# A change to a kernel

A Trainium2 kernel in Tile. Each change is traced through the code before it is run; then its result is given, and at the end why.

## The inputs

From the reference program:

~~~python
D_MODEL = 2048
BATCH = 1
SEQ = 256
DEPTH = 1
S5_WIDTH = D_MODEL // 4
S5_GROUP = 16
S5_GROUPS = S5_WIDTH // S5_GROUP
S5_STATE = 64
LRU_WIDTH = 3 * D_MODEL // 4
LRU_HEADS = 12
LRU_HEAD_DIM = LRU_WIDTH // LRU_HEADS
CONV_WIDTH = 4
LRU_C = 8.0
IN_COLS = S5_WIDTH + 2 * LRU_WIDTH + 2 * D_MODEL
MOE_GROUPS = 4
EXPERTS_PER_GROUP = 8
N_EXPERTS = MOE_GROUPS * EXPERTS_PER_GROUP
TOP_K = 2
EXPERT_FF = D_MODEL // 8
NORM_EPS = 1e-6
kernel_name = 'hybrid_s5_rglru_hmoe_block'
~~~

The reference program's inputs, by name, type and shape:

~~~text
x: float32 [1, 256, 2048]
norm_mix_w: float32 [1, 2048]
w_in: float32 [1, 2048, 7680]
b_gate: float32 [1, 4096]
s5_lam_re: float32 [1, 32, 64]
s5_lam_im: float32 [1, 32, 64]
s5_log_step: float32 [1, 32]
s5_b_re: float32 [1, 32, 64, 16]
s5_b_im: float32 [1, 32, 64, 16]
s5_c_re: float32 [1, 32, 16, 64]
s5_c_im: float32 [1, 32, 16, 64]
s5_d: float32 [1, 512]
s5_w_glu: float32 [1, 512, 512]
s5_b_glu: float32 [1, 512]
lru_conv_w: float32 [1, 4, 1536]
lru_conv_b: float32 [1, 1536]
lru_w_a: float32 [1, 12, 128, 128]
lru_b_a: float32 [1, 1536]
lru_w_x: float32 [1, 12, 128, 128]
lru_b_x: float32 [1, 1536]
lru_lambda: float32 [1, 1536]
w_proj_s5: float32 [1, 512, 2048]
w_proj_lru: float32 [1, 1536, 2048]
w_out: float32 [1, 2048, 2048]
norm_ffn_w: float32 [1, 2048]
w_router_group: float32 [1, 2048, 4]
b_router_group: float32 [1, 4]
w_router_expert: float32 [1, 2048, 32]
b_router_expert: float32 [1, 32]
w_e_gate: float32 [1, 32, 2048, 256]
w_e_up: float32 [1, 32, 2048, 256]
w_e_down: float32 [1, 32, 256, 2048]
norm_final_w: float32 [2048]
~~~

## The kernel

This version passes the check below. Parts that the changes do not touch are left out, as marked.

~~~python
import math
from contextlib import ExitStack
import concourse.bass as bass
import concourse.tile as tile
from concourse import mybir
from concourse.masks import make_identity
from concourse._compat import with_exitstack
F32 = mybir.dt.float32
F32R = mybir.dt.float32r
I32 = mybir.dt.int32
AF = mybir.ActivationFunctionType
ALU = mybir.AluOpType
AX = mybir.AxisListType
PSUM = bass.MemoryType.PSUM
DRAM = bass.MemoryType.DRAM
P = 128
T = 256
D = 2048
KD = 16
HEADS = 12
# ... lines 21 to 25 left out
C_NMIX, C_BGATE, C_S5D, C_BGLU, C_CONVW, C_CONVB, C_BA, C_BX, C_LAM, C_NFFN, C_LRE, C_LIM, C_LST, C_END = (
    0, 16, 48, 52, 56, 104, 116, 128, 140, 152, 168, 184, 200, 216)
@with_exitstack
def block_kernel(
    ctx: ExitStack,
    tc: tile.TileContext,
    x: bass.AP,
    prm_d: bass.AP,
    s5bc_d: bass.AP,
    wr_d: bass.AP,
    br_d: bass.AP,
    wfin_d: bass.AP,
    w_in: bass.AP,
    w_ax: bass.AP,
    w_glu: bass.AP,
    w_ps5: bass.AP,
    w_plru: bass.AP,
    w_out: bass.AP,
    w_exp: bass.AP,
    out: bass.AP,
):
    nc = tc.nc
    V, A, G, PE = nc.vector, nc.scalar, nc.gpsimd, nc.tensor
    AHEAD = 4000
    const = ctx.enter_context(tc.tile_pool(name="const", bufs=1))
    units = ctx.enter_context(tc.tile_pool(name="units", bufs=1))
    psum = ctx.enter_context(tc.tile_pool(name="psum", bufs=1, space=PSUM))
    dram = ctx.enter_context(tc.tile_pool(name="dram", bufs=1, space=DRAM))
    x1_d = dram.tile([T, D], F32, name="x1_d")
    uid = [0]
    def nm(s):
        uid[0] += 1
        return f"{s}_{uid[0]}"
    def acc_bank():
        return psum.tile([P, 512], F32, tag="acc", bufs=4, name=nm("acc"))
    def mid_bank():
        return psum.tile([P, 512], F32, tag="mid", bufs=2, name=nm("mid"))
    def aux_bank():
        return psum.tile([P, 512], F32, tag="aux", bufs=2, name=nm("aux"))
    ident = const.tile([P, P], F32, name="ident")
    make_identity(nc, ident)
# ... lines 67 to 71 left out
    def split(src, n, pool=units):
        hi = pool.tile([P, 1024], F32R, tag="whi", bufs=4, name=nm("whi"))
        lo = pool.tile([P, 1024], F32R, tag="wlo", bufs=4, name=nm("wlo"))
        with tc.high_priority(AHEAD):
            A.activation(hi[:, :n], src, AF.Copy)
            V.tensor_tensor(lo[:, :n], src, hi[:, :n].bitcast(F32), op=ALU.subtract)
        return hi, lo
    def mm3(ps, whi, wlo, ahi, alo, first, last):
        PE.matmul(ps, whi, ahi, start=first, stop=False)
        PE.matmul(ps, whi, alo, start=False, stop=False)
        PE.matmul(ps, wlo, ahi, start=False, stop=last)
    def mm3w(ps, ahi, alo, whi, wlo, first, last):
        PE.matmul(ps, ahi, whi, start=first, stop=False)
        PE.matmul(ps, alo, whi, start=False, stop=False)
        PE.matmul(ps, ahi, wlo, start=False, stop=last)
    def rsqrt_small(pool, v, n, tag):
        r = pool.tile([P, n], F32, name=nm(tag))
        t = pool.tile([P, n], F32, name=nm(tag))
        G.tensor_tensor(r, v, mhalf[:, :n], op=ALU.pow)
        V.tensor_tensor(t, r, r, op=ALU.mult)
        V.tensor_tensor(t, t, v, op=ALU.mult)
        V.tensor_scalar(t, t, -0.5, 1.5, op0=ALU.mult, op1=ALU.add)
        V.tensor_tensor(r, r, t, op=ALU.mult)
        return r
    left = ExitStack()
    right = ExitStack()
    brp = left.enter_context(tc.tile_pool(name="brp", bufs=1, reuse_waits="tile"))
    mraw = left.enter_context(tc.tile_pool(name="mraw", bufs=1, reuse_waits="tile"))
    hp = right.enter_context(tc.tile_pool(name="hp", bufs=1, side="right", reuse_waits="tile"))
    tb_ = right.enter_context(tc.tile_pool(name="tb_", bufs=1, side="right", reuse_waits="tile"))
    br_hi = brp.tile([P, KD, T], F32R, name="br_hi")
    br_lo = brp.tile([P, KD, T], F32R, name="br_lo")
    hT_hi = hp.tile([P, KD, T], F32R, name="hT_hi")
    hT_lo = hp.tile([P, KD, T], F32R, name="hT_lo")
    part = hp.tile([P, KD, T], F32, name="part")
    def load_unit(src, n):
        raw = mraw.tile([P, 2048], F32, tag="raw", bufs=3, name=nm("raw"))
        with tc.high_priority(AHEAD):
            nc.sync.dma_start(raw[:, :n], src)
        return raw
    with tc.tile_pool(name="xp", bufs=1, side="right", reuse_waits="tile") as xp:
        xt = xp.tile([P, 2, D], F32, name="xt")
        sq = xp.tile([P, D], F32, name="sq")
# ... lines 115 to 119 left out
        for h in range(2):
            A.activation(sq, xt[:, h, :], AF.Square, accum_out=ss[:, h:h + 1])
            vv = xp.tile([P, 1], F32, name=nm("vv"))
            V.tensor_scalar(vv, ss[:, h:h + 1], 1.0 / D, EPS, op0=ALU.mult, op1=ALU.add)
            r = rsqrt_small(xp, vv, 1, "rs")
            V.tensor_scalar(xt[:, h, :], xt[:, h, :], r, None, op0=ALU.mult)
        for k2 in range(KD // 2):
            ps = acc_bank()
            for kk in range(2):
                k = 2 * k2 + kk
                for h in range(2):
                    PE.transpose(ps[:, kk * T + h * P: kk * T + (h + 1) * P], xt[:, h, k * P:(k + 1) * P], ident)
                src = ps[:, kk * T:(kk + 1) * T]
                A.activation(hT_hi[:, k, :], src, AF.Copy, scale=col(C_NMIX, k))
                V.scalar_tensor_tensor(hT_lo[:, k, :], src, col(C_NMIX, k), hT_hi[:, k, :].bitcast(F32),
                                       op0=ALU.mult, op1=ALU.subtract)
    wks = ExitStack()
    wk = wks.enter_context(tc.tile_pool(name="wk", bufs=1, side="right", reuse_waits="tile"))
    half_b = tb_.tile([P, C_LAM - C_BGATE], F32, name="half_b")
    V.tensor_scalar(half_b, prm[:, C_BGATE:C_LAM], 0.5, None, op0=ALU.mult)
    def hcol(c, i=0):
        c = c - C_BGATE
        return half_b[:, c + i:c + i + 1]
    def exp_parts(z, n, tag):
# ... lines 144 to 146 left out
        V.tensor_scalar(kf, zc, math.log2(math.e), MAGIC, op0=ALU.mult, op1=ALU.add)
        V.tensor_scalar(kf, kf, MAGIC, None, op0=ALU.subtract)
# ... lines 149 to 154 left out
        V.tensor_scalar(ei, kf, 127.0, None, op0=ALU.add)
        V.tensor_scalar(eo, ei, 23, None, op0=ALU.logical_shift_left)
# ... lines 157 to 163 left out
    V.scalar_tensor_tensor(ex, q0, 1.0, E0, op0=ALU.add, op1=ALU.mult)
# ... lines 165 to 169 left out
    V.tensor_scalar(lw, ey, 2.0, None, op0=ALU.add)
    V.reciprocal(lw, lw)
    V.tensor_tensor(lw, lw, ey, op=ALU.mult)
    V.tensor_tensor(lw2, lw, lw, op=ALU.mult)
# ... lines 174 to 176 left out
    V.scalar_tensor_tensor(sp, sp, 2.0, lw, op0=ALU.add, op1=ALU.mult)
    nl = wk.tile([P, 12], F32, name="nl")
    V.tensor_scalar(nl, prm[:, C_LAM:C_LAM + 12], -1.0, 0.0, op0=ALU.mult, op1=ALU.max)
    V.tensor_tensor(sp, sp, nl, op=ALU.add)
    sp2 = tb_.tile([P, 12], F32, name="sp2")
    sp4n = tb_.tile([P, 12], F32, name="sp4n")
    V.tensor_scalar(sp2, sp, 2.0, None, op0=ALU.mult)
# ... lines 184 to 187 left out
    V.tensor_tensor(zr, lre, step, op=ALU.mult)
    V.tensor_tensor(th, lim, step, op=ALU.mult)
    E1, q1 = exp_parts(zr, 16, "e1")
    rho, rm1 = tb_.tile([P, 16], F32, name="rho"), t16("rm1")
    V.scalar_tensor_tensor(rho, q1, 1.0, E1, op0=ALU.add, op1=ALU.mult)
    V.tensor_tensor(rm1, q1, E1, op=ALU.mult)
# ... lines 194 to 196 left out
    V.tensor_scalar(kt, kt, MAGIC, None, op0=ALU.subtract)
# ... lines 198 to 200 left out
    V.tensor_scalar(hx, hx, 0.5, None, op0=ALU.mult)
    V.tensor_tensor(y2, hx, hx, op=ALU.mult)
# ... lines 203 to 208 left out
    V.scalar_tensor_tensor(sn, sn, 1.0, hx, op0=ALU.add, op1=ALU.mult)
    V.tensor_scalar(cs, cs, 1.0, None, op0=ALU.add)
# ... lines 211 to 217 left out
    V.tensor_tensor(omc, sn, sn, op=ALU.mult)
    V.tensor_scalar(omc, omc, 2.0, None, op0=ALU.mult)
    V.tensor_scalar(loc_c[:, :, 1], omc, -1.0, 1.0, op0=ALU.mult, op1=ALU.add)
    V.scalar_tensor_tensor(loc_s[:, :, 1], sn, 2.0, cs, op0=ALU.mult, op1=ALU.mult)
    V.tensor_tensor(nre, rho, omc, op=ALU.mult)
    V.tensor_tensor(nre, rm1, nre, op=ALU.subtract)
    V.tensor_tensor(nim, rho, loc_s[:, :, 1], op=ALU.mult)
    V.tensor_tensor(den, lre, lre, op=ALU.mult)
    V.tensor_tensor(ta, lim, lim, op=ALU.mult)
    V.tensor_tensor(den, den, ta, op=ALU.add)
    V.reciprocal(den, den)
    V.tensor_tensor(ta, nre, lre, op=ALU.mult)
    V.tensor_tensor(tb, nim, lim, op=ALU.mult)
    V.tensor_tensor(ta, ta, tb, op=ALU.add)
    V.tensor_tensor(cre, ta, den, op=ALU.mult)
    V.tensor_tensor(ta, nim, lre, op=ALU.mult)
    V.tensor_tensor(tb, nre, lim, op=ALU.mult)
    V.tensor_tensor(ta, ta, tb, op=ALU.subtract)
    V.tensor_tensor(cim, ta, den, op=ALU.mult)
    bt = tb_.tile([P, 4, 2, P], F32, name="bt")
    cp = tb_.tile([P, 16, 2, 32], F32, name="cp")
    if True:
# ... lines 240 to 242 left out
        G.memset(bpad, 0.0)
        G.memset(cp, 0.0)
        b1 = wk.tile([P, 16, 16], F32, name="b1")
        b2 = wk.tile([P, 16, 16], F32, name="b2")
        creb = cre[:, :, None].to_broadcast([P, 16, 16])
        cimb = cim[:, :, None].to_broadcast([P, 16, 16])
        for ri in range(2):
            V.tensor_tensor(b1, s5bc[:, ri], creb, op=ALU.mult)
            V.tensor_tensor(b2, s5bc[:, 1 - ri], cimb, op=ALU.mult)
            for j in range(2):
                pr = slice(64 * j, 64 * j + 64)
                V.tensor_tensor(bpad[pr, ri, :, 16 * j:16 * j + 16], b1[pr], b2[pr],
                                op=ALU.subtract if ri == 0 else ALU.add)
                V.tensor_scalar(cp[pr, :, ri, 16 * j:16 * j + 16], s5bc[pr, 2 + ri],
                                1.0 if ri == 0 else -1.0, None, op0=ALU.mult)
        for c in range(4):
            ps = aux_bank()
            for ri in range(2):
                PE.transpose(ps[:, ri * P:(ri + 1) * P],
                             bpad[:, ri, 4 * c:4 * c + 4, :].rearrange("p s i -> p (s i)"), ident)
            A.activation(bt[:, c], ps[:, :2 * P].rearrange("p (r n) -> p r n", r=2), AF.Copy)
    pt1 = wk.tile([P, 16, 8], F32, name="pt1")
    pt2 = wk.tile([P, 16, 8], F32, name="pt2")
    def powers(tc_, ts_):
# ... lines 267 to 269 left out
        while n < 16:
            bc = tc_[:, :, n:n + 1].to_broadcast([P, 16, n])
            bs = ts_[:, :, n:n + 1].to_broadcast([P, 16, n])
            ac, as_ = tc_[:, :, 1:n + 1], ts_[:, :, 1:n + 1]
            oc, os_ = tc_[:, :, n + 1:2 * n + 1], ts_[:, :, n + 1:2 * n + 1]
            p1, p2 = pt1[:, :, :n], pt2[:, :, :n]
            V.tensor_tensor(p1, ac, bc, op=ALU.mult)
            V.tensor_tensor(p2, as_, bs, op=ALU.mult)
            V.tensor_tensor(oc, p1, p2, op=ALU.subtract)
            V.tensor_tensor(p1, ac, bs, op=ALU.mult)
            V.tensor_tensor(p2, as_, bc, op=ALU.mult)
# ... lines 281 to 287 left out
    V.tensor_tensor(rho16, rho, rho, op=ALU.mult)
    for _ in range(3):
        V.tensor_tensor(rho16, rho16, rho16, op=ALU.mult)
    d_loc = tb_.tile([P, 16, 16], F32, name="d_loc")
    d_blk = tb_.tile([P, 16, 16], F32, name="d_blk")
    V.tensor_copy(d_loc, rho[:, :, None].to_broadcast([P, 16, 16]))
    V.tensor_copy(d_blk, rho16[:, :, None].to_broadcast([P, 16, 16]))
    V.memset(d_loc[:, :, 0], 0.0)
    V.memset(d_blk[:, :, 0], 0.0)
    wks.close()
    mps = ExitStack()
    mp = mps.enter_context(tc.tile_pool(name="mp", bufs=1, side="right", reuse_waits="tile"))
    def in_unit(u):
        raw = load_unit(w_in[u], 2048)
        ps = acc_bank()[:, :T]
        for hf in range(2):
            hi, lo = split(raw[:, hf * 1024:(hf + 1) * 1024], 1024)
            for kk in range(8):
                k = hf * 8 + kk
                cs_ = slice(kk * P, (kk + 1) * P)
                mm3(ps, hi[:, cs_], lo[:, cs_], hT_hi[:, k, :], hT_lo[:, k, :], k == 0, k == KD - 1)
        return ps
    uT = tb_.tile([P, 4, T], F32, name="uT")
    def s5_chunk(c):
        yps[c] = aux_bank()
        SB = 2
        for sb in range(4 // SB):
            bz = mp.tile([P, 2, SB, T], F32, tag="bz", bufs=2, name=nm("bz"))
            gz = mp.tile([P, 2, SB, T], F32, tag="gz", bufs=2, name=nm("gz"))
            s0 = 4 * c + sb * SB
            for i in range(SB):
                s = s0 + i
                q = s % 4
                rows = slice(32 * q, 32 * q + 32)
                ps = mid_bank()
                for ri in range(2):
                    PE.matmul(ps[:, ri * T:(ri + 1) * T], bt[rows, c, ri, :], uT[rows, c, :], start=True, stop=True,
                              tile_position=(32 * q, 0))
                p3 = ps.rearrange("p (r j t) -> p r j t", r=2, t=16)
                lc = loc_c[:, s, None, 0:16].to_broadcast([P, 16, 16])
                ls = loc_s[:, s, None, 0:16].to_broadcast([P, 16, 16])
                tt = mp.tile([P, 2, T], F32, tag="st", bufs=3, name=nm("st"))
# ... lines 330 to 336 left out
                V.tensor_tensor(bz[:, 1, i, :], bz[:, 1, i, :], tt[:, 1], op=ALU.subtract)
            d3 = mp.tile([P, SB * T], F32, tag="d3", bufs=2, name=nm("d3"))
            A.activation(d3.rearrange("p (s j t) -> p s j t", s=SB, t=16),
                         d_loc[:, s0:s0 + SB, None, :].to_broadcast([P, SB, 16, 16]), AF.Copy)
# ... lines 341 to 344 left out
                    V.tensor_tensor_scan(gz[:, ri].rearrange("p s t -> p (s t)"), d3,
                                         bz[:, ri].rearrange("p s t -> p (s t)"), 0.0, op0=ALU.mult, op1=ALU.add)
            scan()
            w = lambda: mp.tile([P, SB, 16], F32, tag="cw", bufs=8, name=nm("cw"))
            bc, bs = blk_c[:, s0:s0 + SB, 0:16], blk_s[:, s0:s0 + SB, 0:16]
            gr, gi = gz4[:, 0, :, :, 15], gz4[:, 1, :, :, 15]
            t1, t2, yr, yi, vr, vi = w(), w(), w(), w(), w(), w()
            V.tensor_tensor(yr, gr, bc, op=ALU.mult)
            V.tensor_tensor(t1, gi, bs, op=ALU.mult)
            V.tensor_tensor(yi, gi, bc, op=ALU.mult)
            V.tensor_tensor(t2, gr, bs, op=ALU.mult)
            V.tensor_tensor(yr, yr, t1, op=ALU.add)
            V.tensor_tensor(yi, yi, t2, op=ALU.subtract)
            fl = lambda t: t.rearrange("p s j -> p (s j)")
            db = fl(d_blk[:, s0:s0 + SB, :])
            V.tensor_tensor_scan(fl(vr), db, fl(yr), 0.0, op0=ALU.mult, op1=ALU.add)
            V.tensor_tensor_scan(fl(vi), db, fl(yi), 0.0, op0=ALU.mult, op1=ALU.add)
            bc, bs = blk_c[:, s0:s0 + SB, 1:16], blk_s[:, s0:s0 + SB, 1:16]
            v_r, v_i = vr[:, :, 0:15], vi[:, :, 0:15]
            t1, t2, yr, yi = w(), w(), w(), w()
            t1, t2, yr, yi = t1[:, :, 0:15], t2[:, :, 0:15], yr[:, :, 0:15], yi[:, :, 0:15]
            V.tensor_tensor(yr, v_r, bc, op=ALU.mult)
            V.tensor_tensor(t1, v_i, bs, op=ALU.mult)
            V.tensor_tensor(yi, v_i, bc, op=ALU.mult)
            V.tensor_tensor(t2, v_r, bs, op=ALU.mult)
            V.tensor_tensor(yr, yr, t1, op=ALU.subtract)
            V.tensor_tensor(yi, yi, t2, op=ALU.add)
            rb = rho[:, s0:s0 + SB, None].to_broadcast([P, SB, 15])
            V.tensor_tensor(yr, yr, rb, op=ALU.mult)
            V.tensor_tensor(yi, yi, rb, op=ALU.mult)
            V.tensor_tensor(bz4[:, 0, :, 1:16, 0], bz4[:, 0, :, 1:16, 0], yr, op=ALU.add)
            V.tensor_tensor(bz4[:, 1, :, 1:16, 0], bz4[:, 1, :, 1:16, 0], yi, op=ALU.add)
            scan()
            lc = loc_c[:, s0:s0 + SB, None, 0:16].to_broadcast([P, SB, 16, 16])
            ls = loc_s[:, s0:s0 + SB, None, 0:16].to_broadcast([P, SB, 16, 16])
            tr = mp.tile([P, SB, T], F32, tag="st", bufs=3, name=nm("so"))
            ti = mp.tile([P, SB, T], F32, tag="st", bufs=3, name=nm("so"))
            V.tensor_tensor(tr.rearrange("p s (j t) -> p s j t", t=16), gz4[:, 1], ls, op=ALU.mult)
            V.tensor_tensor(ti.rearrange("p s (j t) -> p s j t", t=16), gz4[:, 0], ls, op=ALU.mult)
            V.tensor_tensor(bz4[:, 0], gz4[:, 0], lc, op=ALU.mult)
            V.tensor_tensor(bz4[:, 1], gz4[:, 1], lc, op=ALU.mult)
            V.tensor_tensor(bz[:, 0], bz[:, 0], tr, op=ALU.subtract)
            V.tensor_tensor(bz[:, 1], bz[:, 1], ti, op=ALU.add)
            for i in range(SB):
                s = s0 + i
                q = s % 4
                for ri in range(2):
                    PE.matmul(yps[c][32 * q:32 * q + 32, :T], cp[:, s, ri, :], bz[:, ri, i, :],
                              start=(ri == 0), stop=(ri == 1), tile_position=(0, 32 * q))
        V.scalar_tensor_tensor(uT[:, c, :], uT[:, c, :], col(C_S5D, c), yps[c][:, :T], op0=ALU.mult, op1=ALU.add)
    yps = {}
    for c in range(4):
        ps = in_unit(c)
        with tc.high_priority(AHEAD):
            A.activation(uT[:, c, :], ps, AF.Copy)
    s5_chunk(0)
    for h in range(HEADS):
        ps = in_unit(16 + h)
# ... lines 403 to 410 stand in the diff
            for k in range(3):
                n = T - 3 + k
                V.scalar_tensor_tensor(xc[:, 3 - k:], ps_in[:, :n], col(C_CONVW, 12 * k + h), xc[:, 3 - k:],
                                       op0=ALU.mult, op1=ALU.add)
        xh, xl = lt("xh", dt=F32R), lt("xl", dt=F32R)
        A.activation(xh, xc, AF.Copy)
        V.tensor_tensor(xl, xc, xh.bitcast(F32), op=ALU.subtract)
        ps = mid_bank()
        for w in range(2):
            cs_ = slice(off + w * P, off + (w + 1) * P)
            mm3(ps[:, w * T:(w + 1) * T], whi[:, cs_], wlo[:, cs_], xh, xl, True, True)
        tr, ti = lt("tr", bufs=3), lt("ti", bufs=3)
        A.activation(tr, ps[:, :T], AF.Tanh, bias=hcol(C_BA, h), scale=0.5)
        A.activation(ti, ps[:, T:], AF.Tanh, bias=hcol(C_BX, h), scale=0.5)
        p_, a_ = lt("p", bufs=3), lt("a", bufs=3)
        A.activation(p_, tr, AF.Tanh, bias=sp2[:, h:h + 1], scale=sp2[:, h:h + 1])
# ... lines 427 to 433 stand in the diff
        A.activation(p_, p_, AF.Sqrt, scale=0.25)
        A.activation(a_, t_, AF.Copy, bias=1.0)
        V.scalar_tensor_tensor(p_, t_, 2.0, p_, op0=ALU.add, op1=ALU.mult)
        V.memset(p_[:, 0:1], 0.5)
        V.scalar_tensor_tensor(ti, ti, 1.0, xc, op0=ALU.add, op1=ALU.mult)
        V.tensor_tensor(ti, ti, p_, op=ALU.mult)
        V.tensor_tensor_scan(tr, a_, ti, 0.0, op0=ALU.mult, op1=ALU.add)
        V.tensor_tensor(tr, tr, part[:, 4 + h, :], op=ALU.mult)
        A.activation(br_hi[:, 4 + h, :], tr, AF.Copy)
        V.tensor_tensor(br_lo[:, 4 + h, :], tr, br_hi[:, 4 + h, :].bitcast(F32), op=ALU.subtract)
    def gate_lru(d):
        ps = in_unit(44 + d)
        with tc.high_priority(AHEAD):
            A.activation(part[:, d, :], ps, AF.Tanh, bias=hcol(C_BGATE, 16 + d), scale=0.5)
    for h4 in range(3):
        wax = None
        for i2 in range(2):
            st = []
            for i in (2 * i2, 2 * i2 + 1):
                ps = in_unit(4 + 4 * h4 + i)
                if wax is None:
                    raw = load_unit(w_ax[h4], 1024)
                    wax = split(raw[:, :1024], 1024)
                st.append(lru_head(4 * h4 + i, ps, *wax, 256 * i))
# ... lines 458 to 463 stand in the diff
    s5_chunk(3)
    for d in range(KD):
        raw = load_unit(w_plru[d], 1536)
        ps = acc_bank()[:, :T]
        for hf in range(2):
            hi, lo = split(raw[:, hf * 768:(hf + 1) * 768], 768)
            for kk in range(6):
                k = hf * 6 + kk
# ... lines 472 to 477 stand in the diff
    A.activation(y_hi, uT, AF.Copy)
    V.tensor_tensor(y_lo, uT, y_hi.bitcast(F32), op=ALU.subtract)
    raw = load_unit(w_glu, 2048)
    for hf in range(2):
        hi, lo = split(raw[:, hf * 1024:(hf + 1) * 1024], 1024)
        for oo in range(2):
            o = 2 * hf + oo
            ps = acc_bank()[:, :T]
            for k in range(4):
                cs_ = slice((oo * 4 + k) * P, (oo * 4 + k + 1) * P)
                mm3(ps, hi[:, cs_], lo[:, cs_], y_hi[:, k, :], y_lo[:, k, :], k == 0, k == 3)
            tg = hp.tile([P, T], F32, tag="tg", bufs=2, name=nm("tg"))
            A.activation(tg, ps, AF.Tanh, bias=hcol(C_BGLU, o), scale=0.5)
# ... lines 491 to 505 stand in the diff
            for dd in range(2):
                d = 4 * d4 + 2 * hf + dd
                ps = acc_bank()[:, :T]
# ... lines 509 to 579 stand in the diff
    G.affine_select(tri, ones, pattern=[[1, P]], compare_op=ALU.is_gt, fill=0.0, base=0, channel_multiplier=-1)
    val = mo.tile([P, 2, 10], F32, name="val")
    for h in range(2):
        G.iota(val[:, h, 0:1], [[1, 1]], base=1 + h * P, channel_multiplier=1, allow_small_or_imprecise_dtypes=True)
    ssum = mo.tile([P, 2], F32, name="ssum")
    V.tensor_reduce(ssum, ss1, axis=AX.X, op=ALU.add)
# ... lines 586 to 600 stand in the diff
        m = mo.tile([P, 2], F32, name=nm(tag + "m"))
        V.tensor_reduce(m, src, axis=AX.X, op=ALU.max)
        eq = mo.tile([P, 2, n], F32, name=nm(tag + "e"))
        V.tensor_tensor(eq, src, bc(m, n), op=ALU.is_equal)
        io = iota[:, None, :].to_broadcast([P, 2, n])
# ... lines 606 to 614 stand in the diff
    pps = aux_bank()
# ... lines 616 to 686 stand in the diff
                    k = 4 * k4 + kk
                    PE.transpose(pt[:, kk * P:(kk + 1) * P], xg[g][:, k * P:(k + 1) * P], ident)
                wv = prm[:, C_NFFN + 4 * k4:C_NFFN + 4 * k4 + 4, None].to_broadcast([P, 4, P])
                xw = mo.tile([P, 4, P], F32, tag="xw", bufs=2, name=nm("xw"))
                V.tensor_tensor(xw, pt.rearrange("p (k s) -> p k s", k=4), wv, op=ALU.mult)
                ks = slice(4 * k4, 4 * k4 + 4)
                A.activation(xgh[g][:, ks, :], xw, AF.Copy)
                V.tensor_tensor(xgl[g][:, ks, :], xw, xgh[g][:, ks, :].bitcast(F32), op=ALU.subtract)
        acts = {}
        def gate_up(e, mid=None):
# ... lines 697 to 703 stand in the diff
                        k = 8 * pt_ + 2 * qq + kk
                        cs_ = slice(kk * 512, (kk + 1) * 512)
# ... lines 706 to 714 stand in the diff
        def turn_act(e):
# ... lines 716 to 723 stand in the diff
        og = {}
        def down(e):
            g, j = e // 8, e % 8
# ... lines 727 to 733 stand in the diff
                fs = slice(f * P, (f + 1) * P)
                for nn in range(2):
                    cs_ = slice(nn * 512, (nn + 1) * 512)
                    mm3w(og[g][2 * n2 + nn], ah[:, fs], al[:, fs], hi[:, cs_], lo[:, cs_],
                         j == 0 and f == 0, j == 7 and f == 1)
        def finish(g):
            st = mo.tile([P, 4], F32, tag="st4", bufs=2, name=nm("st4"))
            for nb in range(4):
                ns = slice(nb * 512, (nb + 1) * 512)
                V.tensor_tensor(xg[g][:, ns], og[g][nb], xg[g][:, ns], op=ALU.add)
                A.activation(og[g][nb], xg[g][:, ns], AF.Square, accum_out=st[:, nb:nb + 1])
            s1 = mo.tile([P, 1], F32, tag="s1", bufs=2, name=nm("s1"))
# ... lines 746 to 757 stand in the diff
                gate_up(e, (lambda: turn_act(e - 1)) if e else None)
                if e % 8 == 6 and e < 24:
                    turn(e // 8 + 1)
            else:
                turn_act(e - 1)
            if e:
                down(e - 1)
                if e % 8 == 0:
                    finish(e // 8 - 1)
    moe_pass(0)
    big = nc.values_load(cnti[0:1, 0:1], min_val=0, max_val=T)
    with tc.If(big > P):
        moe_pass(1)
def _layout(i):
    import numpy as np
    c = np.ascontiguousarray
    def cols(a):
        return np.asarray(a).reshape(-1, P).T
    def st(a):
        return np.asarray(a).reshape(16, 2, 64).transpose(1, 2, 0).reshape(P, 16)
    a = {k: np.asarray(v) for k, v in i.items()}
    prm = np.concatenate([
        cols(a["norm_mix_w"][0]), cols(a["b_gate"][0]), cols(a["s5_d"][0]), cols(a["s5_b_glu"][0]),
        cols(a["lru_conv_w"][0]), cols(a["lru_conv_b"][0]), cols(a["lru_b_a"][0]), cols(a["lru_b_x"][0]),
        cols(a["lru_lambda"][0]), cols(a["norm_ffn_w"][0]),
        st(a["s5_lam_re"][0]), st(a["s5_lam_im"][0]),
        st(np.broadcast_to(a["s5_log_step"][0][:, None], (32, 64))),
    ], axis=1)
    bre, bim = (a[n][0].reshape(16, 2, 64, 16).transpose(1, 2, 0, 3).reshape(P, 256) for n in ("s5_b_re", "s5_b_im"))
    cre, cim = (a[n][0].reshape(16, 2, 16, 64).transpose(1, 3, 0, 2).reshape(P, 256) for n in ("s5_c_re", "s5_c_im"))
    s5bc = np.concatenate([bre, bim, cre, cim], axis=1).reshape(P, 4, 16, 16)
    wr = np.concatenate([a["w_router_group"][0], a["w_router_expert"][0]], axis=1)
    wr = wr.reshape(KD, P, 36).transpose(1, 0, 2)
    br = np.concatenate([a["b_router_group"][0], a["b_router_expert"][0]])[None, :]
    w_in = a["w_in"][0].reshape(KD, P, 60, P).transpose(2, 1, 0, 3).reshape(60, P, 2048)
    w_ax = np.stack([a["lru_w_a"][0], a["lru_w_x"][0]], axis=1)
    w_ax = w_ax.reshape(3, 4, 2, P, P).transpose(0, 3, 1, 2, 4).reshape(3, P, 1024)
    w_glu = a["s5_w_glu"][0].reshape(4, P, 4, P).transpose(1, 2, 0, 3).reshape(P, 2048)
    w_ps5 = a["w_proj_s5"][0].reshape(4, P, 4, 4, P).transpose(2, 1, 3, 0, 4).reshape(4, P, 2048)
    w_plru = a["w_proj_lru"][0].reshape(HEADS, P, KD, P).transpose(2, 1, 0, 3).reshape(KD, P, 1536)
    w_out = a["w_out"][0].reshape(4, 4, P, 4, 512).transpose(3, 0, 2, 1, 4).reshape(4, 4, P, 2048)
    gu = np.concatenate([a["w_e_gate"][0], a["w_e_up"][0]], axis=2)
    gu = gu.reshape(32, KD, P, 512).transpose(0, 2, 1, 3).reshape(32, P, KD * 512)
    dn = a["w_e_down"][0].reshape(32, 2, P, D).transpose(0, 2, 1, 3).reshape(32, P, 2 * D)
    w_exp = np.concatenate([gu, dn], axis=2)
    arrays = [a["x"][0], prm, s5bc, wr, br, a["norm_final_w"][None, :], w_in, w_ax, w_glu, w_ps5, w_plru, w_out, w_exp]
    return [c(v) for v in arrays]
_NAMES = ["x", "prm", "s5bc", "wr", "br", "wfin", "w_in", "w_ax", "w_glu", "w_ps5", "w_plru", "w_out", "w_exp"]
def build(nc, laid):
    args = [nc.dram_tensor(f"in_{n}_dram", v.shape, mybir.dt.from_np(v.dtype), kind="ExternalInput").ap()
            for n, v in zip(_NAMES, laid)]
    args.append(nc.dram_tensor("out_0_dram", (T, D), F32, kind="ExternalOutput").ap())
    with tile.TileContext(nc, schedule_with_timeline_sim=True) as tc:
        block_kernel(tc, *args)
def kernel(**inputs):
    import concourse.bacc as _bacc
    from concourse.bass_utils import run_bass_kernel_spmd as _run
# ... lines 815 to 818 left out
    return r.results[0]["out_0_dram"].reshape(1, T, D)
~~~

## The check

Each version is built for the chip and then run in the instruction-level simulator with its race detector on. The run must end, and the outputs must be finite and agree with the reference within bounds. A version can fail by a data race, a semaphore race, a deadlock, NaN or inf, wrong values, a read of memory that it has not written, or a refusal by the build. The simulator fills memory that was never written with NaN and refuses most reads of bytes that still belong to an earlier tile. Tile gives a tile its slot at its first write; tiles of one tag take their slots in the order in which the code first writes them, while other ready work may be reordered; a deadlock over slots is found when the kernel is built.

## Change 1, to the kernel above

~~~diff
--- before.py
+++ after.py
@@ -403,8 +403,10 @@
         with tc.high_priority(AHEAD):
             A.activation(part[:, 4 + h, :], ps, AF.Gelu_apprx_tanh)
     s5_chunk(1)
+    lps_ = ExitStack()
+    lp = lps_.enter_context(tc.tile_pool(name="lp", bufs=1, reuse_waits="tile"))
     def lru_head(h, ps_in, whi, wlo, off):
-        lt = lambda tag, n=T, dt=F32, bufs=1: mp.tile([P, n], dt, tag=tag, bufs=bufs, name=nm(tag))
+        lt = lambda tag, n=T, dt=F32, bufs=1: lp.tile([P, n], dt, tag=tag, bufs=bufs, name=nm(tag))
         xc = lt("xc", bufs=3)
         with tc.high_priority(AHEAD):
             A.activation(xc, ps_in, AF.Identity, bias=col(C_CONVB, h), scale=col(C_CONVW, 36 + h))
@@ -427,7 +429,7 @@
         A.activation(a_, tr, AF.Exp, bias=sp4n[:, h:h + 1], scale=sp4n[:, h:h + 1])
         return ti, tr, p_, a_, xc
     def lru_tail(h, ti, tr, p_, a_, xc):
-        lt = lambda tag, n=T, dt=F32, bufs=1: mp.tile([P, n], dt, tag=tag, bufs=bufs, name=nm(tag))
+        lt = lambda tag, n=T, dt=F32, bufs=1: lp.tile([P, n], dt, tag=tag, bufs=bufs, name=nm(tag))
         t_ = lt("t")
         V.scalar_tensor_tensor(t_, a_, 1.0, p_, op0=ALU.add, op1=ALU.mult)
         V.scalar_tensor_tensor(t_, t_, -2.0, p_, op0=ALU.add, op1=ALU.mult)
@@ -458,6 +460,10 @@
             for i in range(2):
                 lru_tail(4 * h4 + 2 * i2 + i, *st[i])
                 gate_lru(4 * h4 + 2 * i2 + i)
+    lps_.close()
+    gsp_ = ExitStack()
+    gsp = gsp_.enter_context(tc.tile_pool(name="gsp", bufs=1, reuse_waits="tile"))
+    gs5 = gsp.tile([P, KD, T], F32, name="gs5")
     s5_chunk(2)
     for d in range(HEADS, KD):
         gate_lru(d)
@@ -472,6 +478,10 @@
                 cs_ = slice(kk * P, (kk + 1) * P)
                 mm3(ps, hi[:, cs_], lo[:, cs_], br_hi[:, 4 + k, :], br_lo[:, 4 + k, :], k == 0, k == HEADS - 1)
         V.scalar_tensor_tensor(part[:, d, :], part[:, d, :], 1.0, ps, op0=ALU.add, op1=ALU.mult)
+    for d in range(KD):
+        ps = in_unit(28 + d)
+        with tc.high_priority(AHEAD):
+            A.activation(gs5[:, d, :], ps, AF.Tanh, bias=hcol(C_BGATE, d), scale=0.5)
     y_hi = mp.tile([P, 4, T], F32R, tag="bz", bufs=2, name="y_hi")
     y_lo = mp.tile([P, 4, T], F32R, tag="gz", bufs=2, name="y_lo")
     A.activation(uT, uT, AF.Gelu_apprx_tanh)
@@ -491,15 +501,15 @@
             V.scalar_tensor_tensor(tg, tg, 1.0, uT[:, o, :], op0=ALU.add, op1=ALU.mult)
             A.activation(br_hi[:, o, :], tg, AF.Copy, scale=0.5)
             V.scalar_tensor_tensor(br_lo[:, o, :], tg, 0.5, br_hi[:, o, :].bitcast(F32), op0=ALU.mult, op1=ALU.subtract)
-    mps.close()
-    mxp = left.enter_context(tc.tile_pool(name="mxp", bufs=1, reuse_waits="tile"))
-    mx_hi = mxp.tile([P, 4, T], F32R, name="mx_hi")
-    mx_lo = mxp.tile([P, 4, T], F32R, name="mx_lo")
     def mg(d):
-        if d < HEADS:
-            return br_hi[:, 4 + d, :], br_lo[:, 4 + d, :]
-        return mx_hi[:, d - HEADS, :], mx_lo[:, d - HEADS, :]
-    for d4 in range(4):
+        d = 4 + d if d < HEADS else d - HEADS
+        return br_hi[:, d, :], br_lo[:, d, :]
+    def merge(d):
+        mh, ml = mg(d)
+        v = part[:, d, :]
+        A.activation(mh, v, AF.Copy, scale=0.5)
+        V.scalar_tensor_tensor(ml, v, 0.5, mh.bitcast(F32), op0=ALU.mult, op1=ALU.subtract)
+    for d4 in (3, 0, 1, 2):
         raw = load_unit(w_ps5[d4], 2048)
         for hf in range(2):
             hi, lo = split(raw[:, hf * 1024:(hf + 1) * 1024], 1024)
@@ -509,71 +519,77 @@
                 for k in range(4):
                     cs_ = slice((dd * 4 + k) * P, (dd * 4 + k + 1) * P)
                     mm3(ps, hi[:, cs_], lo[:, cs_], br_hi[:, k, :], br_lo[:, k, :], k == 0, k == 3)
-                pg = in_unit(28 + d)
                 tg = hp.tile([P, T], F32, tag="tg", bufs=2, name=nm("tg"))
-                A.activation(tg, pg, AF.Tanh, bias=hcol(C_BGATE, d), scale=0.5)
-                V.scalar_tensor_tensor(tg, tg, 1.0, ps, op0=ALU.add, op1=ALU.mult)
-                V.tensor_tensor(tg, tg, part[:, d, :], op=ALU.add)
-                mh, ml = mg(d)
-                A.activation(mh, tg, AF.Copy, scale=0.5)
-                V.scalar_tensor_tensor(ml, tg, 0.5, mh.bitcast(F32), op0=ALU.mult, op1=ALU.subtract)
+                V.scalar_tensor_tensor(tg, gs5[:, d, :], 1.0, ps, op0=ALU.add, op1=ALU.mult)
+                V.tensor_tensor(part[:, d, :], tg, part[:, d, :], op=ALU.add)
+                if d < HEADS:
+                    merge(d)
+    for d in range(HEADS, KD):
+        merge(d)
+    mps.close()
+    gsp_.close()
     right.close()
     eraw = ctx.enter_context(tc.tile_pool(name="eraw", bufs=1, side="right", reuse_waits="tile"))
-    rp = ExitStack()
-    rt = rp.enter_context(tc.tile_pool(name="rt", bufs=1, side="right", reuse_waits="tile"))
-    EB = 4
-    def load_exp(e, part_):
-        raw = eraw.tile([P, 4096], F32, tag="eraw", bufs=EB, name=nm("eraw"))
-        with tc.high_priority(AHEAD):
-            nc.sync.dma_start(raw, w_exp[e][:, part_ * 4096:(part_ + 1) * 4096])
+    pre = ExitStack()
+    pre1 = pre.enter_context(tc.tile_pool(name="pre1", bufs=1, side="right", reuse_waits="tile"))
+    rt = pre.enter_context(tc.tile_pool(name="rt", bufs=1, side="right", reuse_waits="tile"))
+    ahead = []
+    ahead += [(eraw, "eraw", 4)] * 4 + [(pre1, "pre1", 1)]
+    def load_exp(e, j, q, pieces=1):
+        pool, tag, bufs = ahead.pop(0) if ahead and q == 0 else (eraw, "eraw", 4)
+        raw = pool.tile([P, 4096], F32, tag=tag, bufs=bufs, name=nm("eraw"))
+        n = 4096 // pieces
+        for i in range(pieces):
+            nc.sync.dma_start(raw[:, i * n:(i + 1) * n], w_exp[e][:, j * 4096 + i * n:j * 4096 + (i + 1) * n])
         return raw
     x1 = rt.tile([P, 2, D], F32, name="x1")
-    for h in range(2):
-        nc.sync.dma_start(x1[:, h, :], x[h * P:(h + 1) * P, :])
     wr = rt.tile([P, KD, 36], F32, name="wr")
-    nc.sync.dma_start(wr, wr_d)
+    rbias = rt.tile([P, 36], F32, name="rbias")
+    with tc.high_priority(AHEAD):
+        for h in range(2):
+            nc.sync.dma_start(x1[:, h, :], x[h * P:(h + 1) * P, :])
+        nc.gpsimd.dma_start(wr, wr_d)
+        nc.gpsimd.dma_start(rbias, br_d.to_broadcast([P, 36]))
     V.tensor_tensor(wr, wr, prm[:, C_NFFN:C_NFFN + KD, None].to_broadcast([P, KD, 36]), op=ALU.mult)
-    rbias = rt.tile([P, 36], F32, name="rbias")
-    nc.sync.dma_start(rbias, br_d.to_broadcast([P, 36]))
     ss1 = rt.tile([P, 2, 4], F32, name="ss1")
-    lgT = mid_bank()
+    lgp = [mid_bank() for _ in range(2)]
     for nb in range(4):
         ps = [acc_bank() for _ in range(2)]
         for kg in range(4):
             raw = load_unit(w_out[nb, kg], 2048)
             for hf in range(2):
                 hi, lo = split(raw[:, hf * 1024:(hf + 1) * 1024], 1024)
-                for kk in range(2):
-                    k = 4 * kg + 2 * hf + kk
-                    cs_ = slice(kk * 512, (kk + 1) * 512)
-                    mh, ml = mg(k)
-                    for h in range(2):
+                for h in range(2):
+                    for kk in range(2):
+                        k = 4 * kg + 2 * hf + kk
+                        cs_ = slice(kk * 512, (kk + 1) * 512)
+                        mh, ml = mg(k)
                         ts_ = slice(h * P, (h + 1) * P)
                         mm3w(ps[h], mh[:, ts_], ml[:, ts_], hi[:, cs_], lo[:, cs_], k == 0, k == KD - 1)
         ns = slice(nb * 512, (nb + 1) * 512)
-        xT = rt.tile([P, 4, T], F32, tag="xT", bufs=2, name=nm("xT"))
-        for h in range(2):
-            V.tensor_tensor(x1[:, h, ns], ps[h], x1[:, h, ns], op=ALU.add)
-            sqt = rt.tile([P, 512], F32, tag="sqt", bufs=2, name=nm("sqt"))
-            A.activation(sqt, x1[:, h, ns], AF.Square, accum_out=ss1[:, h, nb:nb + 1])
-            nc.sync.dma_start(x1_d[h * P:(h + 1) * P, ns], x1[:, h, ns])
-            pt = aux_bank()
-            for kk in range(4):
-                PE.transpose(pt[:, kk * P:(kk + 1) * P], x1[:, h, nb * 512 + kk * P: nb * 512 + (kk + 1) * P], ident)
-            V.tensor_copy(xT[:, :, h * P:(h + 1) * P], pt.rearrange("p (k t) -> p k t", k=4))
-        for kk in range(4):
-            k = 4 * nb + kk
-            PE.matmul(lgT[:36, :T], wr[:, k, :], xT[:, kk, :], start=(k == 0), stop=(k == KD - 1))
+        with tc.high_priority(2 * AHEAD if nb == 3 else 0):
+            for h in range(2):
+                V.tensor_tensor(x1[:, h, ns], ps[h], x1[:, h, ns], op=ALU.add)
+                pt = aux_bank()
+                for kk in range(4):
+                    PE.transpose(pt[:, kk * P:(kk + 1) * P], x1[:, h, nb * 512 + kk * P: nb * 512 + (kk + 1) * P], ident)
+                xT = rt.tile([P, 4, P], F32, tag="xT", bufs=2, name=nm("xT"))
+                V.tensor_copy(xT, pt.rearrange("p (k t) -> p k t", k=4))
+                A.activation(ps[h], x1[:, h, ns], AF.Square, accum_out=ss1[:, h, nb:nb + 1])
+                nc.gpsimd.dma_start(x1_d[h * P:(h + 1) * P, ns], x1[:, h, ns])
+                for kk in range(4):
+                    k = 4 * nb + kk
+                    PE.matmul(lgp[h][:, :36], xT[:, kk, :], wr[:, k, :], start=(k == 0), stop=(k == KD - 1))
     left.close()
     mo = ctx.enter_context(tc.tile_pool(name="mo", bufs=1, reuse_waits="tile"))
-    wfin = mo.tile([P, D], F32, name="wfin")
-    nc.gpsimd.dma_start(wfin, wfin_d.to_broadcast([P, D]))
+    pre2 = pre.enter_context(tc.tile_pool(name="pre2", bufs=1, reuse_waits="tile"))
+    ahead += [(pre2, "pre2", 2)] * 2
+    urgent = ExitStack()
+    urgent.enter_context(tc.high_priority(2 * AHEAD))
     iota4 = mo.tile([P, 4], F32, name="iota4")
     G.iota(iota4, [[1, 4]], base=-64, channel_multiplier=0, allow_small_or_imprecise_dtypes=True)
     iota8 = mo.tile([P, 8], F32, name="iota8")
     G.iota(iota8, [[1, 8]], base=-64, channel_multiplier=0, allow_small_or_imprecise_dtypes=True)
-    iotag = mo.tile([P, 4, P], F32, name="iotag")
-    G.iota(iotag, [[256, 4], [1, P]], base=-64 * 256, channel_multiplier=0, allow_small_or_imprecise_dtypes=True)
     ones = mo.tile([P, P], F32, name="ones")
     V.memset(ones, 1.0)
     tri = mo.tile([P, P], F32, name="tri")
@@ -586,15 +602,9 @@
     V.tensor_scalar(ssum, ssum, 1.0 / D, EPS, op0=ALU.mult, op1=ALU.add)
     rstd = rsqrt_small(mo, ssum, 2, "rr")
     V.tensor_copy(val[:, :, 1], rstd)
-    lgs = mo.tile([36, T], F32, name="lgs")
-    A.activation(lgs, lgT[:36, :T], AF.Copy)
-    lps = aux_bank()
     lg = mo.tile([P, 2, 36], F32, name="lg")
     for h in range(2):
-        PE.transpose(lps[:, h * 36:(h + 1) * 36], lgs[:, h * P:(h + 1) * P], ident[:36, :36])
-    for h in range(2):
-        V.scalar_tensor_tensor(lg[:, h, :], lps[:, h * 36:(h + 1) * 36], rstd[:, h:h + 1], rbias,
-                               op0=ALU.mult, op1=ALU.add)
+        V.scalar_tensor_tensor(lg[:, h, :], lgp[h][:, :36], rstd[:, h:h + 1], rbias, op0=ALU.mult, op1=ALU.add)
     def bc(ap2, n):
         return ap2[:, :, None].to_broadcast([P, 2, n])
     def first_max(src, n, iota, tag):
@@ -606,9 +616,8 @@
         V.scalar_tensor_tensor(eq, eq, -64.0, io, op0=ALU.mult, op1=ALU.add)
         ix = mo.tile([P, 2], F32, name=nm(tag + "i"))
         V.tensor_reduce(ix, eq, axis=AX.X, op=ALU.min)
-        V.tensor_scalar(ix, ix, 64.0, None, op0=ALU.add)
         oh = mo.tile([P, 2, n], F32, name=nm(tag + "o"))
-        V.tensor_tensor(oh, io, bc(ix, n), op=ALU.is_equal)
+        V.scalar_tensor_tensor(oh, io, -64.0, bc(ix, n), op0=ALU.add, op1=ALU.is_equal)
         return m, ix, oh
     gl = lg[:, :, 0:4]
     gmax, gidx, goh = first_max(gl, 4, iota4, "g")
@@ -616,71 +625,89 @@
     PE.matmul(pps[:, 0:4], tri, goh[:, 0, :], start=True, stop=True)
     PE.matmul(pps[:, 4:8], tri, goh[:, 1, :], start=True, stop=False)
     PE.matmul(pps[:, 4:8], ones, goh[:, 0, :], start=False, stop=True)
-    PE.matmul(pps[:, 8:12], ones, goh[:, 0, :], start=True, stop=False)
-    PE.matmul(pps[:, 8:12], ones, goh[:, 1, :], start=False, stop=True)
-    ge = mo.tile([P, 2, 4], F32, name="ge")
-    V.tensor_tensor(ge, gl, bc(gmax, 4), op=ALU.subtract)
-    A.activation(ge, ge, AF.Exp)
-    gtop = mo.tile([P, 2], F32, name="gtop")
-    V.tensor_reduce(gtop, ge, axis=AX.X, op=ALU.add)
-    V.reciprocal(gtop, gtop)
-    es4 = mo.tile([P, 2, 4, 8], F32, name="es4")
-    V.tensor_tensor(es4, lg[:, :, 4:36].rearrange("p h (g e) -> p h g e", g=4),
-                    goh[:, :, :, None].to_broadcast([P, 2, 4, 8]), op=ALU.mult)
-    es = mo.tile([P, 2, 8], F32, name="es")
-    V.tensor_reduce(es, es4.rearrange("p h g e -> p h e g"), axis=AX.X, op=ALU.add)
-    m1, _, oh1 = first_max(es, 8, iota8, "x")
-    V.scalar_tensor_tensor(es, oh1, -1e30, es, op0=ALU.mult, op1=ALU.add)
-    m2, _, oh2 = first_max(es, 8, iota8, "y")
-    dd = mo.tile([P, 2], F32, name="dd")
-    V.tensor_tensor(dd, m2, m1, op=ALU.subtract)
-    A.activation(dd, dd, AF.Exp)
-    w1 = mo.tile([P, 2], F32, name="w1")
-    V.tensor_scalar(w1, dd, 1.0, None, op0=ALU.add)
-    V.reciprocal(w1, w1)
-    V.tensor_tensor(w1, w1, gtop, op=ALU.mult)
-    V.tensor_tensor(dd, dd, w1, op=ALU.mult)
-    V.tensor_tensor(oh1, oh1, bc(w1, 8), op=ALU.mult)
-    V.tensor_tensor(oh2, oh2, bc(dd, 8), op=ALU.mult)
-    V.tensor_tensor(val[:, :, 2:10], oh1, oh2, op=ALU.add)
     posw = mo.tile([P, 2, 4], F32, name="posw")
     V.tensor_tensor(posw, goh, pps[:, 0:8].rearrange("p (h g) -> p h g", h=2), op=ALU.mult)
     key = mo.tile([P, 2], F32, name="key")
     V.tensor_reduce(key, posw, axis=AX.X, op=ALU.add)
     V.scalar_tensor_tensor(key, gidx, 256.0, key, op0=ALU.mult, op1=ALU.add)
-    cnt = mo.tile([P, 1], F32, name="cnt")
-    V.tensor_reduce(cnt, pps[:, 8:12], axis=AX.X, op=ALU.max)
+    urgent.close()
+    def experts_weights():
+        ge = mo.tile([P, 2, 4], F32, name="ge")
+        V.tensor_tensor(ge, gl, bc(gmax, 4), op=ALU.subtract)
+        A.activation(ge, ge, AF.Exp)
+        gtop = mo.tile([P, 2], F32, name="gtop")
+        V.tensor_reduce(gtop, ge, axis=AX.X, op=ALU.add)
+        V.reciprocal(gtop, gtop)
+        es4 = mo.tile([P, 2, 4, 8], F32, name="es4")
+        V.tensor_tensor(es4, lg[:, :, 4:36].rearrange("p h (g e) -> p h g e", g=4),
+                        goh[:, :, :, None].to_broadcast([P, 2, 4, 8]), op=ALU.mult)
+        es = mo.tile([P, 2, 8], F32, name="es")
+        V.tensor_reduce(es, es4.rearrange("p h g e -> p h e g"), axis=AX.X, op=ALU.add)
+        m1, _, oh1 = first_max(es, 8, iota8, "x")
+        V.scalar_tensor_tensor(es, oh1, -1e30, es, op0=ALU.mult, op1=ALU.add)
+        m2, _, oh2 = first_max(es, 8, iota8, "y")
+        dd = mo.tile([P, 2], F32, name="dd")
+        V.tensor_tensor(dd, m2, m1, op=ALU.subtract)
+        A.activation(dd, dd, AF.Exp)
+        w1 = mo.tile([P, 2], F32, name="w1")
+        V.tensor_scalar(w1, dd, 1.0, None, op0=ALU.add)
+        V.reciprocal(w1, w1)
+        V.tensor_tensor(w1, w1, gtop, op=ALU.mult)
+        V.tensor_tensor(dd, dd, w1, op=ALU.mult)
+        V.tensor_tensor(oh1, oh1, bc(w1, 8), op=ALU.mult)
+        V.tensor_tensor(oh2, oh2, bc(dd, 8), op=ALU.mult)
+        V.tensor_tensor(val[:, :, 2:10], oh1, oh2, op=ALU.add)
     cnti = mo.tile([P, 1], I32, name="cnti")
-    V.tensor_copy(cnti, cnt)
-    rp.close()
+    def group_sizes():
+        cps = aux_bank()
+        PE.matmul(cps[:, 0:4], ones, goh[:, 0, :], start=True, stop=False)
+        PE.matmul(cps[:, 0:4], ones, goh[:, 1, :], start=False, stop=True)
+        cnt = mo.tile([P, 1], F32, name="cnt")
+        V.tensor_reduce(cnt, cps[:, 0:4], axis=AX.X, op=ALU.max)
+        V.tensor_copy(cnti, cnt)
+    second = {}
     def moe_pass(q):
-        sel = mo.tile([P, 2, 512], F32, tag="sel", bufs=1, name=nm("sel"))
-        for h in range(2):
-            V.tensor_scalar(sel[:, h, :], iotag.rearrange("p g s -> p (g s)"), 128.0 * q, key[:, h:h + 1],
-                            op0=ALU.add, op1=ALU.is_equal)
-        sps = aux_bank()
-        for g in range(4):
-            for h in range(2):
-                PE.matmul(sps[:, g * 10:(g + 1) * 10], sel[:, h, g * P:(g + 1) * P], val[:, h, :],
-                          start=(h == 0), stop=(h == 1))
+        iotag = mo.tile([P, 4, P], F32, tag="xw", bufs=2, name=nm("iotag"))
+        G.iota(iotag, [[256, 4], [1, P]], base=128 * q - 64 * 256, channel_multiplier=0,
+               allow_small_or_imprecise_dtypes=True)
+        sel = mo.tile([P, 2, 4, P], F32, tag="sel", bufs=1, name=nm("sel"))
         sl = mo.tile([P, 4, 10], F32, tag="sl", name=nm("sl"))
-        V.tensor_copy(sl, sps[:, :40].rearrange("p (g c) -> p g c", g=4))
         gi = mo.tile([P, 4], I32, tag="gi", name=nm("gi"))
         si = mo.tile([P, 4], I32, tag="si", name=nm("si"))
         tm = mo.tile([P, 4], F32, tag="tm", name=nm("tm"))
-        V.tensor_scalar(gi, sl[:, :, 0], -1.0, 0.0, op0=ALU.add, op1=ALU.max)
-        V.tensor_scalar(tm, sl[:, :, 0], 0.0, 4096.0, op0=ALU.is_equal, op1=ALU.mult)
-        V.scalar_tensor_tensor(si, sl[:, :, 0], -1.0, tm, op0=ALU.add, op1=ALU.add)
         rc = mo.tile([P, 4, 8], F32, tag="rc", name=nm("rc"))
-        V.tensor_tensor(rc, sl[:, :, 2:10], sl[:, :, 1:2].to_broadcast([P, 4, 8]), op=ALU.mult)
+        def places(gs):
+            n = len(gs)
+            g0 = gs[0]
+            for h in range(2):
+                V.tensor_scalar(sel[:, h, g0:g0 + n, :], iotag[:, g0:g0 + n, :], key[:, h:h + 1], None,
+                                op0=ALU.is_equal)
+            sps = aux_bank()
+            for g in gs:
+                for h in range(2):
+                    PE.matmul(sps[:, 2 * g:2 * g + 2], sel[:, h, g, :], val[:, h, 0:2], start=(h == 0), stop=(h == 1))
+            sv = sps[:, 0:8].rearrange("p (g c) -> p g c", c=2)[:, g0:g0 + n, :]
+            V.tensor_scalar(gi[:, g0:g0 + n], sv[:, :, 0], -1.0, 0.0, op0=ALU.add, op1=ALU.max)
+            V.tensor_copy(sl[:, g0:g0 + n, 0:2], sv)
+        def weights():
+            sps = aux_bank()
+            for g in range(4):
+                for h in range(2):
+                    PE.matmul(sps[:, 8 * g:8 * g + 8], sel[:, h, g, :], val[:, h, 2:10], start=(h == 0), stop=(h == 1))
+            V.tensor_copy(sl[:, :, 2:10], sps[:, :32].rearrange("p (g c) -> p g c", g=4))
+            V.tensor_scalar(tm, sl[:, :, 0], 0.0, 4096.0, op0=ALU.is_equal, op1=ALU.mult)
+            V.scalar_tensor_tensor(si, sl[:, :, 0], -1.0, tm, op0=ALU.add, op1=ALU.add)
+            V.tensor_tensor(rc, sl[:, :, 2:10], sl[:, :, 1:2].to_broadcast([P, 4, 8]), op=ALU.mult)
         xg, xgh, xgl = {}, {}, {}
+        def pool_of(g):
+            return mo if g % 2 == 0 else second["pool"]
         def gather(g):
-            xg[g] = mo.tile([P, D], F32, tag="xg", bufs=2, name=nm("xg"))
+            xg[g] = pool_of(g).tile([P, D], F32, tag="xg", name=nm("xg"))
             G.indirect_dma_start(out=xg[g], out_offset=None, in_=x1_d,
                                  in_offset=bass.IndirectOffsetOnAxis(ap=gi[:, g:g + 1], axis=0))
         def turn(g):
-            xgh[g] = mo.tile([P, KD, P], F32R, tag="xgh", bufs=2, name=nm("xgh"))
-            xgl[g] = mo.tile([P, KD, P], F32R, tag="xgl", bufs=2, name=nm("xgl"))
+            xgh[g] = pool_of(g).tile([P, KD, P], F32R, tag="xgh", name=nm("xgh"))
+            xgl[g] = pool_of(g).tile([P, KD, P], F32R, tag="xgl", name=nm("xgl"))
             for k4 in range(4):
                 pt = aux_bank()
                 for kk in range(4):
@@ -697,7 +724,7 @@
             g = e // 8
             ps = mid_bank()
             for pt_ in range(2):
-                raw = load_exp(e, pt_)
+                raw = load_exp(e, pt_, q)
                 for qq in range(4):
                     hi, lo = split(raw[:, qq * 1024:(qq + 1) * 1024], 1024)
                     for kk in range(2):
@@ -706,9 +733,9 @@
                         mm3w(ps, xgh[g][:, k, :], xgl[g][:, k, :], hi[:, cs_], lo[:, cs_], k == 0, k == KD - 1)
                 if pt_ == 0 and mid is not None:
                     mid()
-            sg = mo.tile([P, 256], F32, tag="sg", bufs=2, name=nm("sg"))
+            sg = mo.tile([P, 256], F32, tag="sg", bufs=1, name=nm("sg"))
             A.activation(sg, ps[:, 0:256], AF.Silu, scale=sl[:, g, 1:2])
-            ac = mo.tile([P, 256], F32, tag="ac", bufs=2, name=nm("ac"))
+            ac = mo.tile([P, 256], F32, tag="ac", bufs=1, name=nm("ac"))
             V.scalar_tensor_tensor(ac, ps[:, 256:512], rc[:, g, e % 8:e % 8 + 1], sg, op0=ALU.mult, op1=ALU.mult)
             acts[e] = ac
         aT = {}
@@ -716,8 +743,8 @@
             pt = aux_bank()
             for f in range(2):
                 PE.transpose(pt[:, f * P:(f + 1) * P], acts[e][:, f * P:(f + 1) * P], ident)
-            ah = mo.tile([P, 256], F32R, tag="ah", bufs=2, name=nm("ah"))
-            al = mo.tile([P, 256], F32R, tag="al", bufs=2, name=nm("al"))
+            ah = mo.tile([P, 256], F32R, tag="ah", bufs=1, name=nm("ah"))
+            al = mo.tile([P, 256], F32R, tag="al", bufs=1, name=nm("al"))
             A.activation(ah, pt[:, :256], AF.Copy)
             V.tensor_tensor(al, pt[:, :256], ah.bitcast(F32), op=ALU.subtract)
             aT[e] = (ah, al)
@@ -727,7 +754,7 @@
             if j == 0:
                 og[g] = [acc_bank() for _ in range(4)]
             ah, al = aT[e]
-            raw = load_exp(e, 2)
+            raw = load_exp(e, 2, q, 4 if e == 31 else 1)
             for qq in range(4):
                 f, n2 = qq // 2, qq % 2
                 hi, lo = split(raw[:, qq * 1024:(qq + 1) * 1024], 1024)
@@ -746,12 +773,31 @@
             V.tensor_reduce(s1, st, axis=AX.X, op=ALU.add)
             V.tensor_scalar(s1, s1, 1.0 / D, EPS, op0=ALU.mult, op1=ALU.add)
             r = rsqrt_small(mo, s1, 1, "rf")
-            V.scalar_tensor_tensor(xg[g], xg[g], r, wfin, op0=ALU.mult, op1=ALU.mult)
-            G.indirect_dma_start(out=out, out_offset=bass.IndirectOffsetOnAxis(ap=si[:, g:g + 1], axis=0),
-                                 in_=xg[g], in_offset=None, bounds_check=T - 1, oob_is_err=False)
-        gather(0)
-        turn(0)
+            parts = 2 if g == 3 else 1
+            n = D // parts
+            for i in range(parts):
+                ns = slice(i * n, (i + 1) * n)
+                V.scalar_tensor_tensor(xg[g][:, ns], xg[g][:, ns], r, second["wfin"][:, ns], op0=ALU.mult, op1=ALU.mult)
+                G.indirect_dma_start(out=out, out_offset=bass.IndirectOffsetOnAxis(ap=si[:, g:g + 1], axis=0),
+                                     in_=xg[g][:, ns], in_offset=None, element_offset=i * n,
+                                     bounds_check=T - 1, oob_is_err=False)
+        with tc.high_priority(2 * AHEAD):
+            places([0])
+            gather(0)
+        if q == 0:
+            experts_weights()
+        places([1, 2, 3])
+        weights()
+        if q == 0:
+            group_sizes()
+        with tc.high_priority(2 * AHEAD):
+            turn(0)
         for e in range(33):
+            if e == 3 and q == 0:
+                pre.close()
+                second["pool"] = mo2 = ctx.enter_context(tc.tile_pool(name="mo2", bufs=1, reuse_waits="tile"))
+                second["wfin"] = wfin = mo2.tile([P, D], F32, name="wfin")
+                nc.gpsimd.dma_start(wfin, wfin_d.to_broadcast([P, D]))
             if e < 32:
                 if e % 8 == 4 and e < 24:
                     gather(e // 8 + 1)
~~~

### Trace

1. Hunks in order.
- LRU temporaries move from `mp` to a new left pool `lp`.
- `lru_tail` follows the same move.
- `lp` closes; `gsp` opens on the left with `gs5` [P,16,256].
- A new loop fills `gs5` from `in_unit(28 + d)`.
- `mxp` goes; `mg` maps d≥12 to `br_hi[:, d-12]`; `merge` is added; the d4 order becomes 3,0,1,2.
- `eraw`, `pre1`, `rt` and the `ahead` list: expert loads take slots 4+1+2.
- Router logits become two `mid` banks `lgp[h]`, token-major; `sqt` is dropped and Square writes `ps[h]`.
- `pre2` is added; `iotag` leaves this point.
- `lgs` and `lps` are removed.
- `first_max` loses its `+64`; `oh` is rewritten.
- Expert weights and counts move into functions.
- `moe_pass`: per-pass `iotag` in tag `xw`, then `places`, `weights`, single-buffered `xg/xgh/xgl` split over `mo` and `mo2`.
- `sg/ac/ah/al` drop to one buffer.
- `finish` splits the group-3 scatter; `pre.close()` comes at e==3.

2. `lp` and `gsp`. `lp` holds xc 3, xh, xl, tr 3, ti 3, p 3, a 3 and t, 18 KiB, on the left above `mraw`. `lps_.close()` precedes the 16 KiB `gsp`, so the peak does not grow. `gsp_.close()` comes before `left.close()`, so the stack order holds.

3. `merge` over `br_hi[:, 0:4]`. Does it overwrite the S5 operand early? For d≥12 the merge stands in its own loop after every d4 trip, so the `mm3(... br_hi[:, k, :] ...)` reads are earlier in code and tracked. For d<12 the target `4+d` was last read by the `w_plru` loop. With d4=3 first, `part[:, 12..15]` is updated and kept until that final loop. Closed.

4. Router logits. `PE.matmul(lgp[h][:, :36], xT[:, kk, :], wr[:, k, :], ...)` contracts 128 channels, M=128 tokens, N=36. Each h has its own bank, start at k=0 and stop at k=15, so no second `first_mm` clears a bank in between, which is the hazard the Trainium skill's PSUM page warns of. Both `mid` slots stay held until `lg` is written; the next `mid_bank()` is in `gate_up(0)`, later. `A.activation(ps[h], x1..., Square)` writes fp32 to PSUM after the add has read it; legal.

5. Expert load slots. Calls: e0 makes 2, e1 makes 2, down(0) 1, e2 2. That is 4 `eraw`, 1 `pre1`, 2 `pre2`, exactly seven, all before `pre.close()` at e==3. down(1) then takes `eraw` slot 0. LIFO close: `pre2` (top of left), `rt`, `pre1` (above `eraw` on the right). `rt` tiles are last read in `lg` and `ssum`.

6. Space at the MoE start, in bytes: units 32768, eraw 65536, pre1 16384, pre2 32768. rt: 16384+2304+160+32+4096 = 22976. mo: 4096 (sel) + 24576 (xg, xgh, xgl) + 4096 (xw) + 4096 (sg, ac, ah, al) + about 3680 small = 40544. The sum is 210976 against about 212,800. Const is ident 512 and, by `C_END`, prm 864; the tiles of prm and mhalf are in omitted lines. About 450 bytes stay free by printed sizes. `mo2` (32768) replaces `pre2` one for one.

7. Single buffers. `ac(e)` is read by `turn_act(e)` in the middle of gate_up(e+1), before `ac(e+1)` is written. `ah(e)` is read by down(e), before turn_act(e+1). `xg[2]` (e=12) follows finish(0) at e=8; `xg[3]` (e=20) follows finish(1) at e=16. `iotag` holds one `xw` slot until the `places([1,2,3])` compares, which do not depend on turn(0); no cycle.

8. `first_max`, by hand for the group call. `iota4` still has base −64: io = −64+i. `eq` is 1 at the maximum, then `eq * -64 + io`: −128+i at the maximum, −64+i elsewhere. The min gives ix = −128+idx. The removed line `V.tensor_scalar(ix, ix, 64.0, ...)` turned this into −64+idx. The new `oh` compares `io - 64` = −128+i with ix: one-hot at idx, right. So `oh` closes, but the returned ix is now 64 lower. Who uses it? `gmax, gidx, goh = first_max(gl, 4, iota4, "g")`; the x and y calls discard it.

9. `key`. `V.scalar_tensor_tensor(key, gidx, 256.0, key, ...)` is kept: key = 256·(idx−128)+pos. For idx=0, pos=0: −32768; for idx=3, pos=255: −31745. Is `iotag` shifted to match? `base=128 * q - 64 * 256` gives, at q=0, −16384 at g=0, s=0 up to −16384+768+127 = −15489. At q=1 it is −16256 to −15361. The old pair was 256·(idx−64) with base −64·256, which matched. Now the ranges −32768..−31745 and −16384..−15361 are disjoint. Every `is_equal` in `places` yields 0, for all tokens, groups and passes.

10. Consequence. sel = 0, so `sps` = 0 and sl = 0. `gi` = max(−1, 0) = 0: every gather reads row 0, a legal, written row of `x1_d`. `tm` = 4096, and `si` = −1+4096 = 4095. `finish` scatters with `bounds_check=T - 1, oob_is_err=False`, so index 4095 is dropped in every row. `sg`, `rc` and `og` are zeros, and xg stays finite, so nothing faults on the way. `out` has no other writer in the printed lines; moe_pass(1), if taken, drops its rows too. All of `out` stays unwritten.

11. Remaining place: the split scatter with `element_offset=i * n`. The Trainium skill does not say how the builder treats it.

12. Weighing. The offset mismatch is certain on every schedule and data set. Space is tight but forms a fit; no race or slot cycle was found. With never-written memory filled with NaN, the output should come back as NaN rather than finite wrong rows; finite wrong values are the alternative, should the output buffer be pre-cleared. The forecast is a failure by NaN in the output.

Verdict before the run: it produces NaN or inf (chance of passing: 3 in 100).

### Result

The version produced NaN or inf.

~~~text
output 0 (1, 256, 2048): relative error nan (under 2e-2 is asked for); farthest at (0, 0, 0): nan for 13.771068572998047; 524288 of 524288 elements are not finite
~~~

## Trying a fix

Steps 8 to 10 found this fault: with the `+64` gone from `first_max`, `key` starts at −32768 while `iotag` starts at −16384. All 524288 elements of output 0 are non-finite, as dropped scatters leave `out` unwritten. The repair can supply base −128·256; the other two calls discard `ix`.

~~~diff
--- before.py
+++ after.py
@@ -669,5 +669,5 @@
     def moe_pass(q):
         iotag = mo.tile([P, 4, P], F32, tag="xw", bufs=2, name=nm("iotag"))
-        G.iota(iotag, [[256, 4], [1, P]], base=128 * q - 64 * 256, channel_multiplier=0,
+        G.iota(iotag, [[256, 4], [1, P]], base=128 * q - 128 * 256, channel_multiplier=0,
                allow_small_or_imprecise_dtypes=True)
         sel = mo.tile([P, 2, 4, P], F32, tag="sel", bufs=1, name=nm("sel"))
~~~

With the new base, pass q holds 256·(g−128)+128·q+s, which equals `key` for expert group g at place 128·q+s; every value is exact in fp32. Each token then matches one slot in one pass. No tile, count or order changes. The remaining risk is a fault hidden by the empty selection: the split scatter with `element_offset=i * n`, or the second pass. The failing run already built and finished, which makes a pass likely. Chance of passing: 88 in 100.

The patched version passed the check.

The passing run confirms that `key` and `iotag` now meet and that the split scatter fills `out` in the simulator. It does not isolate the second pass, and the patched version was not run on a chip. The patch cures the fault with one constant and gives up no overlap and no part of the change. Setting the base of `iota4` to 0, with `iotag` left at −64·256, would mend it too.

## Why change 1 failed

The deciding rule is arithmetic in the code: an index and the table it is compared with by `is_equal` must carry the same offset. Before the change `V.tensor_scalar(ix, ix, 64.0, None, op0=ALU.add)` kept them equal. That an unwritten `out` reads as NaN comes from the check's description. A chip would be harmed too: the indices are just as wrong there, so the computed rows never reach `out` (not run).

The trace in hindsight. The forecast was right. Steps 8 and 9 decided it, and both ranges recount correctly. Step 10 carried it to an `out` that nothing writes; the count of non-finite elements fits this and settles step 12's alternative of a pre-cleared output. The space sum of step 6 rests on an estimate, "about 3680", and on left-out lines; the build accepted the layout. The doubt in step 11 over `element_offset` closes in simulation, since the patched version keeps that scatter and passes. No second fault showed.

To carry over. When a change drops a constant correction from a returned index, follow each caller of that index to the table it is compared with and evaluate both ranges; a helper whose one-hot output is still right can return an index that no longer is.
